# A change to a kernel

A Trainium2 kernel in raw Bass for eight cores. Each change is traced through the code before it is run; then its result is given, and at the end why.

## The inputs

From the reference program:

~~~python
D_MODEL = 1024
BATCH = 1
SEQ = 512
DEPTH = 1
N_META = 16
D_RNN = D_MODEL
N_RNN_BLOCKS = 4
RNN_BLOCK = D_RNN // N_RNN_BLOCKS
CONV_WIDTH = 4
LRU_C = 8.0
POOL_WINDOWS = (2, 4, 8, 16)
N_POOL_GROUPS = len(POOL_WINDOWS)
D_POOL = D_MODEL // 2
POOL_GROUP = D_POOL // N_POOL_GROUPS
N_BRANCH = 2
D_IN_PROJ = 2 * D_RNN + D_POOL + N_BRANCH * D_MODEL
PEER_HEADS = 8
PEER_NKEYS = 128
N_EXPERTS = PEER_NKEYS * PEER_NKEYS
PEER_DK = 256
PEER_HALF = PEER_DK // 2
PEER_TOPK = 16
PEER_TOKENS_PER_STEP = 256
ALPHA = (2.0 * DEPTH) ** 0.25
BETA = (8.0 * DEPTH) ** -0.25
LN_EPS = 1e-5
kernel_name = "hybrid_rglru_pool_peer_deepnorm"
_drawn_inputs = setup_inputs
def setup_inputs(seed: int = 0) -> dict:
    key = jax.random.key(seed)
    ks = jax.random.split(key, 26)
    f32 = jnp.float32
    nrm = lambda k, shape, scale: jax.random.normal(k, shape, f32) * scale
    L = DEPTH
    u_a = jax.random.uniform(ks[11], (L, D_RNN), f32, minval=0.9, maxval=0.999)
    a_base = u_a ** (1.0 / LRU_C)
    return {
        "x": nrm(ks[0], (BATCH, SEQ, D_MODEL), 1.0),
        "meta": nrm(ks[1], (N_META, D_MODEL), 1.0),
        "ln_in_g": 1.0 + nrm(ks[2], (D_MODEL,), 0.02),
        "ln_in_b": nrm(ks[3], (D_MODEL,), 0.02),
        "w_in": nrm(ks[4], (L, D_MODEL, D_IN_PROJ), D_MODEL ** -0.5),
        "conv_w": nrm(ks[5], (L, CONV_WIDTH, D_RNN), CONV_WIDTH ** -0.5),
        "conv_b": nrm(ks[6], (L, D_RNN), 0.01),
        "w_rg": nrm(ks[7], (L, N_RNN_BLOCKS, RNN_BLOCK, RNN_BLOCK), RNN_BLOCK ** -0.5),
        "b_rg": nrm(ks[8], (L, N_RNN_BLOCKS, RNN_BLOCK), 0.01),
        "w_ig": nrm(ks[9], (L, N_RNN_BLOCKS, RNN_BLOCK, RNN_BLOCK), RNN_BLOCK ** -0.5),
        "b_ig": nrm(ks[10], (L, N_RNN_BLOCKS, RNN_BLOCK), 0.01),
        "lru_L": jnp.log(a_base) - jnp.log1p(-a_base),
        "w_proj_a": nrm(ks[12], (L, D_RNN, D_MODEL), D_RNN ** -0.5),
        "pool_w": nrm(ks[13], (L, N_POOL_GROUPS, POOL_GROUP, POOL_GROUP), POOL_GROUP ** -0.5),
        "pool_scale": 1.0 + nrm(ks[14], (L, D_POOL), 0.02),
        "w_proj_b": nrm(ks[15], (L, D_POOL, D_MODEL), D_POOL ** -0.5),
        "w_out": nrm(ks[16], (L, D_MODEL, D_MODEL), BETA * D_MODEL ** -0.5),
        "ln1_g": 1.0 + nrm(ks[17], (L, D_MODEL), 0.02),
        "ln1_b": nrm(ks[18], (L, D_MODEL), 0.02),
        "w_q": nrm(ks[19], (L, D_MODEL, PEER_HEADS * PEER_DK), D_MODEL ** -0.5),
        "sub_keys": nrm(ks[20], (L, PEER_HEADS, 2, PEER_NKEYS, PEER_HALF), PEER_HALF ** -0.5),
        "expert_u": nrm(ks[21], (L, N_EXPERTS, D_MODEL), D_MODEL ** -0.5),
        "expert_v": nrm(ks[22], (L, N_EXPERTS, D_MODEL), BETA),
        "ln2_g": 1.0 + nrm(ks[23], (L, D_MODEL), 0.02),
        "ln2_b": nrm(ks[24], (L, D_MODEL), 0.02),
    }
def setup_inputs(seed=0):
    import zlib
    import numpy as np
    out = dict(_drawn_inputs(seed))
    spreads = {}
    factors = {'b_rg': 46.517, 'b_ig': 35.107, 'pool_scale': 3.332, 'ln2_g': 8.487, 'ln2_b': 8.286}
    for name, (base, spread) in spreads.items():
        noise = np.random.default_rng([zlib.crc32(name.encode()), seed]).standard_normal(out[name].shape)
        drawn = base * np.exp(spread * noise) if base else spread * noise
        out[name] = __import__('jax').numpy.asarray(drawn.astype(out[name].dtype))
    for name, factor in factors.items():
        out[name] = (out[name] * factor).astype(out[name].dtype)
    return out
~~~

## The kernel

This version passes the check below. Parts that the changes do not touch are left out, as marked.

~~~python
from contextlib import ExitStack
import concourse.bass as bass
from concourse import mybir
F32 = mybir.dt.float32
F32R = mybir.dt.float32r
U32 = mybir.dt.uint32
ALU = mybir.AluOpType
ACT = mybir.ActivationFunctionType
AX_X = mybir.AxisListType.X
CORES = 8
P = 128
D = 1024
HD = D // 2
META = 16
N = 512
OWN = N // CORES
SEQ = META + N
C = D // P
# ... lines 19 to 21 left out
PW = OWN + 16
# ... lines 23 to 28 left out
EPS = 1e-5
LRU_C = 8.0
NEG = -3.0e38
# ... lines 32 to 42 stand in the diff
BUFS = 8
PIECES = ((0,), (1,), (2, 3))
HEAD_COLS = 2 * P
# ... lines 46 to 54 stand in the diff
STREAM = ([("gr", 0), ("gr", 1), ("rnn", 0), ("gr", 2), ("rnn", 1)] + [("gr", k) for k in range(3, C)]
          + logits(0) + logits(1) + [("rnn", m) for m in range(2, 5)] + [("xp", k) for k in range(C // 2)] + logits(2)
# ... lines 57 to 70 stand in the diff
        self.eng, self.sem, self.n = eng, sem, 0
    def done(self, ins):
        ins.then_inc(self.sem, 1)
        self.n += 1
    def wait(self):
        self.eng.wait_ge(self.sem, self.n)
def layer(nc, xs_d, ln_d, par_d, ident_d, pair_d, sel_d, iota_d, poolw_d, wgr_d, wgl_d, wxp_d, wrnn_d,
# ... lines 78 to 84 left out
    def place(name, shape, dt, cursor=top):
        t = nc.alloc_sbuf_tensor_at(name, shape, dt, offset=cursor[0])
        cursor[0] += size(shape)
        assert cursor[0] <= nc.sbuf_usable_end, (name, cursor[0] - nc.sbuf_usable_end)
        return t
    ring = place("ring", [P, RING, D], F32)
    ident = place("ident", [P, P], F32)
    alpha_ident = place("alpha_ident", [P, P], F32)
    pair = place("pair", [P, P], F32)
    sel2 = place("sel2", [P, OWN], F32)
    iota = place("iota", [P, TOPK], F32)
    par = place("par", [P, NPAR], F32)
    halfb = place("halfb", [P, 2 * C], F32)
# ... lines 98 to 108 stand in the diff
    gr = place("gr", [P, HD], F32)
# ... lines 110 to 112 left out
    tha = place("tha", [P, HD], F32)
    thb = place("thb", [P, HD], F32)
# ... lines 115 to 129 left out
    at_a = r[0]
# ... lines 131 to 136 stand in the diff
    IT = place("IT", [P, 4, SEQ], F32, r)
# ... lines 138 to 140 left out
    htok = place("htok", [P, NT - 1, D], F32, at_x)
    def tile_rows(t):
        rows = TILES[t][1]
        return htown[0:rows, :] if t == OWN_TILE else htok[0:rows, t - 1, :]
    h32 = place("h32", [P, 2, C, P], F32, at_m)
    assert at_x[0] <= at_a and at_m[0] <= at_a + 8 * SEQ * 4
    def transposed_rows(t):
        rows = TILES[t][1]
        return ht32[:, :, PW - OWN:PW] if t == OWN_TILE else h32[:, (t - 1) % 2, :, 0:rows]
    r = [region]
    wo = place("wo", [P, C, D], F32, r)
# ... lines 152 to 157 stand in the diff
    q = place("q", [P, D], F32, r)
    qt = place("qt", [P, D], F32, r)
    final = place("final", [P, HD], F32, r)
    xn = place("xn", [P, HD], F32, r)
    S2 = place("S2", [P, 2, KEYS], F32, r)
    sv = place("sv", [P, 2, TOPK], F32, r)
    si = place("si", [P, 2, TOPK], U32, r)
    sif = place("sif", [P, 2, TOPK], F32, r)
# ... lines 166 to 179 left out
    z = place("z", [P, SLOTS], F32, r)
# ... lines 181 to 187 stand in the diff
        ps = ctx.enter_context(nc.psum_tensor("ps", [P, 8, 512], F32))
        def sem(name):
# ... lines 190 to 203 stand in the diff
        gr_ready, gelt_done, gelt_ready, th_ready = (
            sem(s) for s in ("gr_ready", "gelt_done", "gelt_ready", "th_ready"))
# ... lines 206 to 213 stand in the diff
            sem(s) for s in ("thb_ready", "mrg_ready", "mgt_done", "mgt_act", "mgt_dve"))
        pst_ready, pst_done, nvar_ready, nsd_ready, xn_ready, h1_ready = (
            sem(s) for s in ("pst_ready", "pst_done", "nvar_ready", "nsd_ready", "xn_ready", "h1_ready"))
        h1t_done, h1t_act, h1t_dve, q_done, q_ready, qt_done, qt_ready, s_ready = (
            sem(s) for s in ("h1t_done", "h1t_act", "h1t_dve", "q_done", "q_ready", "qt_done", "qt_ready", "s_ready"))
        idx_ready, ce_ready, cexp_done = sem("idx_ready"), sem("ce_ready"), sem("cexp_done")
        uv_in = [sem(f"uv_in{s}") for s in range(BUFS)]
        last_v_in = [sem(f"last_v_in{i}") for i in range(SPLIT_SLOTS)]
        z_ready, gz_ready, diag_ready, v_used = (
            sem(s) for s in ("z_ready", "gz_ready", "diag_ready", "v_used"))
        first_done, out_ready, out_stored = sem("first_done"), sem("out_ready"), sem("out_stored")
        X_BANK, RI_BANK = (0, 1), (2, 3, 4)
        TR_BANK = ((6, 7), (2, 3), (4, 5), (2, 3), (4, 5))
        GR_BANK, GELT_BANK, GLA_BANK, GLB_BANK = 7, (7, 5), 6, 7
# ... lines 228 to 234 stand in the diff
            return ring_in[ring_slot(name)], 16 * (POS[name] // RING + 1)
        def multiplied(kind):
            return used, max(CONSUMED[name] for name in STREAM if name[0] == kind)
        def rnn_multiplied(m):
            kind, k = RNN[m]
            return (x_done, X_AT[(k, 1)] + 1) if kind == "x" else (ri_done, 8 * k + 8)
        block = ctx.enter_context(nc.Block())
        @block.sync
        def _(sp):
# ... lines 244 to 255 left out
            def stream(names):
                for name in names:
                    i = POS[name]
                    if i >= RING:
                        last = STREAM[i - RING]
                        sp.wait_ge(rnn_split if last[0] == "rnn" else used, CONSUMED[last])
                    sp.dma_start(ring[:, i % RING, :], source(name)).then_inc(ring_in[i % RING], 16)
            def rows_in(k):
                row, rows = TILES[k]
                sp.dma_start(tile_rows(k), xs_d[row:row + rows, :]).then_inc(x_in[k], 16)
# ... lines 266 to 271 left out
            stream(STREAM[7:POS[("xp", 0)]])
# ... lines 273 to 286 stand in the diff
            pool.wait_ge(x_done, len(X_UNITS))
            for k in range(C):
# ... lines 289 to 302 stand in the diff
                if j == 1 or j and j % 8 == 0:
# ... lines 304 to 306 left out
                if j < SLOTS - SPLIT_SLOTS:
                    G.indirect_dma_start(uv[:, j % BUFS, :], None, uv_d,
# ... lines 309 to 318 left out
        def _(pe):
            mm = nc.tensor.matmul
# ... lines 321 to 324 left out
            def halves(bank, stationary, tile, start, stop):
                for half in range(2):
                    last = mm(ps[half * OWN:(half + 1) * OWN, bank, :], stationary,
                              tile[:, half * HD:(half + 1) * HD], start=start, stop=stop)
                return last
# ... lines 330 to 361 left out
            def keep_warm(times, bank):
                for _ in range(times):
                    nc.tensor.transpose(ps[:, bank, 0:P], ident[:, :], ident[:, :])
            def x_unit(c, half):
# ... lines 366 to 371 left out
                for k in range(C):
# ... lines 373 to 375 left out
                    last = three(out, whi[:, m % 2, w], wlo[:, m % 2, w], ht_hi[:, k, cols], ht_lo[:, k, cols],
# ... lines 377 to 381 left out
            def gates_of(n):
# ... lines 383 to 385 left out
                for o in range(4):
                    for half in range(2):
# ... lines 388 to 390 left out
                        cols = SPAN[half]
                        for kc in range(2):
                            at = (o // 2) * 512 + kc * 256 + (o % 2) * P
                            x = (2 * n + kc) % 4
                            last = three(ps[:, RI_BANK[u % len(RI_BANK)], 0:cols.stop - cols.start],
# ... lines 396 to 416 left out
            pe.wait_ge(ht_split, 2 * NT)
# ... lines 418 to 422 left out
            x_chunk(2)
# ... lines 424 to 429 stand in the diff
                    pe.wait_ge(*ring_full(name))
                for g in range(POOL_GROUPS):
                    if k == 0:
                        pe.wait_ge(pooled_ready, g + 1)
                    col = (k % 2) * HD + g * P
                    last = mm(ps[g % 2 * OWN:(g % 2 + 1) * OWN, XP_BANK, g // 2 * P:(g // 2 + 1) * P], pooled[g][:, k, :],
                              ring[:, ring_slot(name), col:col + P], start=k == 0 and g < 2, stop=k == C - 1 and g >= 2)
                if k % 2 == 1:
                    last.then_inc(used, 1)
# ... lines 439 to 444 left out
            pe.wait_ge(pool_in, 16)
            pe.wait_ge(poolt_ready, 1)
            for g in range(POOL_GROUPS):
# ... lines 448 to 453 stand in the diff
            gates_of(2)
# ... lines 455 to 460 left out
            pe.wait_ge(ri_evac, 4 * C)
# ... lines 462 to 467 left out
            for c in range(C):
                pe.wait_ge(ya_ready, c + 1)
# ... lines 470 to 473 left out
            for b in range(2):
                pe.wait_ge(mrg_ready, b + 1)
                for j in (2 * b, 2 * b + 1):
                    last = mm(merged_out(j), tha[:, j * P:(j + 1) * P], ident[:, :], start=False, stop=j % 2 == 1)
                last.then_inc(mgt_done, 1)
            def chunk_of(t):
                def rows(k):
                    at = (k % 4) * P + (k // 4) * OWN
                    return t[:, at:at + OWN]
                return rows
# ... lines 484 to 519 stand in the diff
                for i, rd in enumerate(rounds):
                    for p in range(2):
                        for half in range(2):
                            key = (4 * half + 2 * (rd % 2) + p) * KEYS
                            query = (2 * rd + p) * P + half * OWN
# ... lines 525 to 534 stand in the diff
                    pe.wait_ge(last_v_in[j - SLOTS + SPLIT_SLOTS], 16)
                for part, bank in enumerate(F_BANK):
                    for half in range(2):
                        at = D + half * HD + part * QUARTERS
                        last = mm(ps[half * OWN:(half + 1) * OWN, bank, 0:QUARTERS], diag[:, j % 2, :],
                                  uv[:, j % BUFS, at:at + QUARTERS], start=False, stop=j == SLOTS - 1)
                    if part == 0 and j == SLOTS - 1:
# ... lines 542 to 548 stand in the diff
        def _(act):
            S_ = nc.scalar
            ch = Steps(act, act_step)
            S_.dma_start(ident[:, :], ident_d).then_inc(ident_in, 16)
# ... lines 553 to 560 stand in the diff
                    act.wait_ge(ht_split, 2 * (SPLIT_ORDER.index(t - 2) + 1))
                act.wait_ge(tr_done, 2 * t + 1)
                for c in range(C // 2):
                    ins = S_.activation(transposed_rows(t)[:, c, :], ps[:, TR_BANK[t][0], c * P:c * P + rows],
                                        ACT.Identity, bias=par[:, BIN + c:BIN + c + 1], scale=par[:, GIN + c:GIN + c + 1])
                ins.then_inc(rows_act, 1)
            def weight_high(m):
# ... lines 568 to 570 left out
                S_.activation(whi[:, m % 2, :], ring[:, ring_slot(("rnn", m)), :], ACT.Copy).then_inc(rnn_hi, 1)
            def rows_high(t, parts=range(2)):
                row, rows = TILES[t]
# ... lines 574 to 578 left out
            def x_out(c, half):
                u, cols = X_AT[(c, half)], SPAN[half]
# ... lines 581 to 583 left out
                S_.activation(xrp[:, c % 2, CONV - 1 + cols.start:CONV - 1 + cols.stop],
# ... lines 585 to 593 stand in the diff
            rows_high(1, (0,))
# ... lines 595 to 598 left out
            rows_high(OWN_TILE)
# ... lines 600 to 611 left out
            S_.activation(gr[:, :], ps[:, GR_BANK, :], ACT.Gelu_apprx_tanh).then_inc(gr_ready, 1)
# ... lines 613 to 615 left out
            def xc_high(c):
                act.wait_ge(conv_done, c + 1)
                if c >= 4:
                    act.wait_ge(ri_done, 8 * ((c - 4) // 2) + 8)
                S_.activation(xc_hi[:, c % 4, :], X[:, c, :], ACT.Copy).then_inc(xc_hi_done, 1)
            def gates_out(n, outputs=range(4)):
                if n >= 2:
                    act.wait_ge(mm_done, 2 * n - 2)
                    act.wait_ge(gi_done, 2 * n - 2)
                for o in outputs:
                    for half in range(2):
                        u = 8 * n + 2 * o + half
                        act.wait_ge(ri_done, u + 1)
                        b = (o // 2) * C + 2 * n + o % 2
                        cols = SPAN[half]
                        S_.activation((RT, IT)[o // 2][:, (2 * n + o % 2) % 4, cols],
                                      ps[:, RI_BANK[u % len(RI_BANK)], 0:cols.stop - cols.start], ACT.Tanh,
                                      bias=halfb[:, b:b + 1], scale=0.5).then_inc(ri_evac, 1)
            def decayed(c):
                act.wait_ge(ri_evac, 8 * (c // 2) + 2 * (c % 2) + 2)
# ... lines 636 to 653 stand in the diff
            def mixed_out():
                act.wait_ge(mixt_done, 1)
                for g in range(POOL_GROUPS):
                    S_.activation(mixt[:, g, :], ps[:, MIXT_BANK, g * OWN:(g + 1) * OWN], ACT.Copy,
                                  scale=par[:, PSC + g:PSC + g + 1]).then_inc(mixt_ready, 1)
# ... lines 659 to 676 left out
            weight_high(6)
# ... lines 678 to 683 stand in the diff
            act.wait_ge(poolt_done, 1)
            S_.activation(poolt[:, :, :].rearrange("p g t -> p (g t)"), ps[:, POOLT_BANK, 0:POOL_GROUPS * OWN],
                          ACT.Copy).then_inc(poolt_ready, 1)
# ... lines 687 to 713 left out
            decayed(6)
# ... lines 715 to 721 stand in the diff
            act.wait_ge(*multiplied("gla"))
            S_.activation(tha[:, :], ps[:, GLA_BANK, :], ACT.Tanh, scale=0.5).then_inc(th_ready, 1)
            act.wait_ge(*multiplied("glb"))
            S_.activation(thb[:, :], ps[:, GLB_BANK, :], ACT.Tanh, scale=0.5).then_inc(th_ready, 1)
            act.wait_ge(mgt_done, 1)
            S_.activation(mgt[:, 0:QUARTERS], ps[:, MGT_BANK[0], 0:QUARTERS], ACT.Copy, scale=0.5).then_inc(mgt_act, 1)
            def half_deviation(n):
                act.wait_ge(nvar_ready, n + 1)
# ... lines 730 to 739 stand in the diff
                act.wait_ge(*multiplied(f"q{n}"))
# ... lines 741 to 746 stand in the diff
            weights_exp(0)
            for j in range(SLOTS):
                if j in RETRIEVE_AT:
                    weights_exp(RETRIEVE_AT[j])
                act.wait_ge(z_ready, j + 1)
                S_.activation(gz[:, j:j + 1], z[:, j:j + 1], ACT.Gelu_apprx_tanh).then_inc(gz_ready, 1)
            half_deviation(1)
        @block.vector
        def _(dve):
# ... lines 756 to 761 stand in the diff
            def row_stats(t):
                rows = TILES[t][1]
                dve.wait_ge(x_in[t], 16)
# ... lines 765 to 780 stand in the diff
                                ALU.subtract).then_inc(rnn_split, 1)
            def rows_low(t):
                row, rows = TILES[t]
                for b in range(2):
                    dve.wait_ge(ht_hi_done, 2 * SPLIT_ORDER.index(t) + b + 1)
                    chunks = slice(b * C // 2, (b + 1) * C // 2)
                    V.tensor_tensor(ht_lo[:, chunks, row:row + rows], transposed_rows(t)[:, chunks, :],
                                    ht_hi[:, chunks, row:row + rows].bitcast(F32), ALU.subtract).then_inc(ht_split, 1)
            def transposed(t):
                rows = TILES[t][1]
                dve.wait_ge(tr_done, 2 * t + 2)
                for c in range(C // 2, C):
                    ins = V.tensor_scalar(transposed_rows(t)[:, c, :],
                                          ps[:, TR_BANK[t][1], (c - C // 2) * P:(c - C // 2) * P + rows],
# ... lines 795 to 810 stand in the diff
            weight_low(1)
            row_stats(3)
            row_norm(3)
            row_stats(4)
            transposed(3)
            row_norm(4)
# ... lines 817 to 819 left out
            dve.wait_ge(ident_in, 16)
            V.tensor_scalar(alpha_ident[:, :], ident[:, :], ALPHA, None, ALU.mult).then_inc(alpha_ready, 1)
            dve.wait_ge(rows_act, NT + 1)
            before, own = ht32, ht32[:, :, PW - OWN:]
# ... lines 824 to 874 left out
            def xc_low(c):
                dve.wait_ge(xc_hi_done, c + 1)
                V.tensor_tensor(xc_lo[:, c % 4, :], X[:, c, :], xc_hi[:, c % 4, :].bitcast(F32), ALU.subtract)\
                    .then_inc(xc_split, 1)
            def gated_input(c):
                dve.wait_ge(ri_evac, 8 * (c // 2) + 4 + 2 * (c % 2) + 2)
                dve.wait_ge(xc_split, c + 1)
# ... lines 882 to 888 stand in the diff
                    .then_inc(mm_done, 1)
            def recurrence(c):
                dve.wait_ge(mult_done, c + 1)
                dve.wait_ge(gi_done, c + 1)
                ch.done(V.tensor_tensor(X[:, c, :], X[:, c, :], M[:, c % 4, :], ALU.mult))
# ... lines 894 to 897 left out
                at = (c % 4) * P + (c // 4) * OWN
                V.scalar_tensor_tensor(yat[:, c, :], M[:, c % 4, SEQ - OWN:SEQ], 0.5, gelt[:, at:at + OWN], ALU.mult,
                                       ALU.mult)\
                    .then_inc(ya_ready, 1)
            dve.wait_ge(par_in, 16)
# ... lines 903 to 930 left out
# ... lines 931 to 941 stand in the diff
            dve.wait_ge(*multiplied("yb"))
            V.scalar_tensor_tensor(thb[:, :], thb[:, :], 1.0, ps[:, YB_BANK, :], ALU.add, ALU.mult).then_inc(thb_ready, 1)
            dve.wait_ge(*multiplied("ya"))
            for half in range(2):
                cols = slice(half * QUARTERS, (half + 1) * QUARTERS)
                V.scalar_tensor_tensor(tha[:, cols], tha[:, cols], 1.0, ps[:, YA_BANK, cols], ALU.add, ALU.mult)\
                    .then_inc(mrg_ready, 1)
            dve.wait_ge(mgt_done, 2)
            V.tensor_scalar(mgt[:, QUARTERS:], ps[:, MGT_BANK[1], 0:QUARTERS], 0.5, None, ALU.mult).then_inc(mgt_dve, 1)
            def whole_stats(n):
                st = nstat[:, n, :]
                ch.wait()
                V.bn_aggr(st[:, 0:2], stats[:, n, 0:6 * (n + 1)]).then_inc(pst_ready, 1)
# ... lines 955 to 964 left out
            dve.wait_ge(o_done, 1)
            ch.done(V.bn_stats(stats[:, 0, 0:6], ps[:, O_BANK, :]))
            whole_stats(0)
            inverse_deviation(0)
            for half in range(2):
# ... lines 970 to 986 stand in the diff
                ch.done(V.tensor_scalar(cd[:, 0, :], ci[:, at:at + 8], bits, None, ALU.logical_shift_right))
                ch.done(V.tensor_scalar(cd[:, 1, :], ci[:, at:at + 8], n - 1, None, ALU.bitwise_and))
# ... lines 989 to 1004 left out
                if rd * TOPK + at + 8 == SLOTS:
                    own = slice(8 - SPLIT_SLOTS, 8)
# ... lines 1007 to 1019 left out
            def retrieve(rd):
                n = [rd in rounds for rounds in PIECES].index(True)
                at = 2 * (rd - PIECES[n][0])
# ... lines 1023 to 1084 left out
                    .then_inc(diag_ready, 1)
# ... lines 1086 to 1092 stand in the diff
                    weigh(RETRIEVE_AT[j])
# ... lines 1094 to 1100 left out
            ch.done(V.bn_stats(stats[:, 1, 0:6], ps[:, F_BANK[0], 0:QUARTERS]))
# ... lines 1102 to 1118 stand in the diff
    import numpy as np
# ... lines 1120 to 1122 left out
    def columns(v):
        return np.asarray(v).reshape(-1, P).T
# ... lines 1125 to 1128 left out
    def query_tiles(rounds):
        heads = np.asarray(w_q)[0].reshape(C, P, 2, ROUNDS, HEAD_COLS)[:, :, :, list(rounds)]
        per = 2 // len(rounds)
        return heads.reshape(C // per, per, P, D // per).transpose(0, 2, 1, 3).reshape(C // per, P, D)
    w = np.asarray(w_in)[0]
    n_pool = POOL_GROUPS * P
# ... lines 1135 to 1141 stand in the diff
    halves = np.arange(P) % OWN
    shared = {
        "ln_d": np.stack([np.asarray(v).reshape(2, HD) for v in (ln1_g, ln1_b, ln2_g, ln2_b)], axis=1)
        .reshape(2, 4 * HD),
# ... lines 1146 to 1165 left out
        rows = META + OWN * (core + 1)
# ... lines 1167 to 1176 left out
    out = nc.dram_tensor("out_d", (OWN, D), F32, kind="ExternalOutput")
# ... lines 1178 to 1180 left out
~~~

## The check

Each version is built for the chip and then run in the instruction-level simulator with its race detector on. The run must end, and the outputs must be finite and agree with the reference within bounds. A version can fail by a data race, a semaphore race, a deadlock, NaN or inf, wrong values, a read of memory that it has not written, or a refusal by the build. The simulator fills memory that was never written with NaN and refuses most reads of bytes that still belong to an earlier tile. The race detector takes semaphore waits and drains, with what follows from them, as order. Queue order serves between TensorE's matmuls and transposes, except in the row-tile case below; on another engine it does not order a compute instruction's write after an earlier compute instruction's read, whatever the distance. It also counts as data races, when nothing orders them, two engines on one PSUM bank and 32-partition quadrant, reads included; two matmuls from different row tiles of one tiling mode into one bank and quadrant; and two Pool instructions in which different Q7 cores both read or both write the same 16 partitions, the cores being counted from each operand's start partition. A wait on an engine's compute instruction covers its earlier compute instructions. Most reads of SBUF or PSUM bytes last written under another tensor's name are refused, padding included.

## Change 1, to the kernel above

~~~diff
--- before.py
+++ after.py
@@ -32,11 +32,12 @@
 TILES = ((SEQ - OWN, OWN), (0, P), (P, P), (2 * P, P), (3 * P, SEQ - OWN - 3 * P))
 NT = len(TILES)
 OWN_TILE = 0
+SPREAD_TILE = 1
 SPLIT_ORDER = (1, 2, 0, 3, 4)
 SPAN = (slice(0, 2 * P), slice(2 * P, SEQ))
 X_UNITS = [(0, 0), (1, 0), (0, 1), (1, 1)] + [(c, half) for c in range(2, C) for half in range(2)]
 X_AT = {unit: u for u, unit in enumerate(X_UNITS)}
-CW, CB, BR, BI, LL, PSC, GIN, BIN, LG, LB, MASK = 0, 32, 40, 48, 56, 64, 68, 76, 84, 92, 100
+CW, CB, BR, BI, LL, PSC, GIN, BIN, MASK = 0, 32, 40, 48, 56, 64, 68, 76, 84
 RESETS = N // OWN - 1
 NPAR = MASK + RESETS
 RING = 16
@@ -46,9 +47,9 @@
 GLA_FILL = (2, 3, 5, C, C, C)
 GLB_FILL = (0, 0, 0, 4, 6, C)
 RETRIEVE_AT = {6 + TOPK * rd: rd + 1 for rd in range(ROUNDS - 1)}
-WARM = (16, 6, 10, 8)
+WARM = (16, 1, 4, 8)
 SPLIT_SLOTS = 2
-ROW_ORDER = (0, 1, 4, 5, 2, 3, 6, 7)
+OUT_ORDER = (0, 1, 4, 5, 2, 3, 6, 7)
 def logits(fill):
     return [(kind, k) for kind, ends in (("gla", GLA_FILL), ("glb", GLB_FILL))
             for k in range(ends[fill - 1] if fill else 0, ends[fill])]
@@ -57,14 +58,14 @@
           + [("rnn", m) for m in range(5, 8)] + logits(3) + [("rnn", m) for m in range(8, 11)] + logits(4)
           + [("rnn", 11)] + logits(5)
           + [("yb", k) for k in range(POOL_GROUPS)] + [("ya", k) for k in range(C)]
-          + [(f"q{n}", k // (2 // len(PIECES[n]))) for n in range(len(PIECES))
-             for k in ROW_ORDER if k % (2 // len(PIECES[n])) == 0])
+          + [(f"q{n}", k) for n in range(len(PIECES)) for k in range(len(PIECES[n]) * C // 2)])
 POS = {name: i for i, name in enumerate(STREAM)}
 CONSUMED = {}
 for _name in STREAM:
     CONSUMED[_name] = 1 + sum((other[0] == "rnn") == (_name[0] == "rnn") for other in STREAM[:POS[_name]])
 RNN = [("x", 0), ("x", 1), ("x", 2), ("x", 3), ("g", 0), ("x", 4), ("x", 5), ("g", 1), ("x", 6), ("x", 7),
        ("g", 2), ("g", 3)]
+SQUARED = (5, 6, 7)
 RNN_AT = {name: m for m, name in enumerate(RNN)}
 class Steps:
     def __init__(self, eng, sem):
@@ -98,11 +99,14 @@
     lam = place("lam", [P, 12, C], F32)
     stats = place("stats", [P, NT, 12], F32)
     mv = place("mv", [P, NT, 2], F32)
-    veps = place("veps", [P, NT], F32)
+    nmean = place("nmean", [P, 1], F32)
+    ssq = place("ssq", [P, 1], F32)
     sdev = place("sdev", [P, NT], F32)
     rstd = place("rstd", [P, NT], F32)
     nstat = place("nstat", [P, 2, 10], F32)
-    h1 = place("h1", [P, HD], F32)
+    ln1_rows = place("ln1_rows", [P, P], F32)
+    ln1_cols = place("ln1_cols", [P, 2, 2, HD // P], F32)
+    ones = place("ones", [P, OWN], F32)
     eps = place("eps", [P, 1], F32)
     htown = place("htown", [P, D], F32)
     ht32 = place("ht32", [P, C, PW], F32)
@@ -131,6 +135,7 @@
     A = place("A", [P, 4, SEQ], F32, r)
     at_m = [r[0]]
     M = place("M", [P, 4, SEQ], F32, r)
+    squares = place("squares", [P, D], F32, [r[0]])
     at_late = [r[0] + 2 * SEQ * 4]
     RT = place("RT", [P, 4, SEQ], F32, r)
     at_later = [r[0] + 2 * SEQ * 4]
@@ -152,6 +157,7 @@
     assert r[0] <= region + 2 * C * SEQ * 4
     r_after_wo = r
     r = [region]
+    h1 = place("h1", [P, HD], F32, r)
     h1dup = place("h1dup", [P, D], F32, r)
     junk = place("junk", [P, D], F32, r)
     h1t = place("h1t", [P, HD], F32, r)
@@ -181,7 +187,7 @@
     gz = place("gz", [P, SLOTS], F32, r)
     diag = place("diag", [P, 2, OWN], F32, r)
     r = [max(r[0], r_after_wo[0])]
-    lnh = place("lnh", [P, 2, 2, HD], F32, r)
+    ln_rows = place("ln_rows", [P, 2, 2, HD], F32, r)
     keys = place("keys", [P, 2, D], F32, r)
     uv = place("uv", [P, BUFS, 2 * D], F32, r)
     with ExitStack() as ctx:
@@ -190,14 +196,15 @@
             return ctx.enter_context(nc.semaphore(name))
         ring_in = [sem(f"ring_in{s}") for s in range(RING)]
         x_in = [sem(f"x_in{k}") for k in range(NT)]
-        lnh_in, keys_in, wo_in, ident_in, par_in, const_in, pool_in = (
-            sem(s) for s in ("lnh_in", "keys_in", "wo_in", "ident_in", "par_in", "const_in", "pool_in"))
-        o_done, h1dup_in = sem("o_done"), sem("h1dup_in")
+        ln_in, ln1_in, keys_in, wo_in, ident_in, par_in, const_in, pool_in = (
+            sem(s) for s in ("ln_in", "ln1_in", "keys_in", "wo_in", "ident_in", "par_in", "const_in", "pool_in"))
+        o_done, h1dup_done, h1dup_ready = sem("o_done"), sem("h1dup_done"), sem("h1dup_ready")
+        ones_ready, cols_done, cols_ready, spread = sem("ones_ready"), sem("cols_done"), sem("cols_ready"), sem("spread")
         alpha_ready = sem("alpha_ready")
         used = sem("used")
         rnn_hi, rnn_split = sem("rnn_hi"), sem("rnn_split")
         dve_step, act_step = sem("dve_step"), sem("act_step")
-        one_ready = sem("one_ready")
+        one_ready, nmean_ready = sem("one_ready"), sem("nmean_ready")
         var_ready, sd_ready, h_ready = sem("var_ready"), sem("sd_ready"), sem("h_ready")
         tr_done, rows_act, rows_dve, ht_hi_done, ht_split = (
             sem(s) for s in ("tr_done", "rows_act", "rows_dve", "ht_hi_done", "ht_split"))
@@ -206,8 +213,9 @@
         lam_e, lam_ready = sem("lam_e"), sem("lam_ready")
         x_done, x_evac, conv_done, xc_hi_done, xc_split = (
             sem(s) for s in ("x_done", "x_evac", "conv_done", "xc_hi_done", "xc_split"))
-        ri_done, ri_evac, gi_done, a2_done, mm_done, mult_done, ya_ready = (
-            sem(s) for s in ("ri_done", "ri_evac", "gi_done", "a2_done", "mm_done", "mult_done", "ya_ready"))
+        ri_done, ri_evac, gi_done, a_done, th_done, a2_done, mm_done, mult_done, ya_ready = (
+            sem(s) for s in ("ri_done", "ri_evac", "gi_done", "a_done", "th_done", "a2_done", "mm_done", "mult_done",
+                             "ya_ready"))
         pooled_ready, xp_ready, poolt_done, poolt_ready, mixt_done, mixt_ready = (
             sem(s) for s in ("pooled_ready", "xp_ready", "poolt_done", "poolt_ready", "mixt_done", "mixt_ready"))
         thb_ready, mrg_ready, mgt_done, mgt_act, mgt_dve = (
@@ -228,7 +236,11 @@
         XP_BANK, POOLT_BANK, MIXT_BANK, YB_BANK, YA_BANK, O_BANK = 5, 5, 5, 5, 4, 3
         MGT_BANK, PST_BANK, H1T_BANK = (0, 1), (1, 2), (2, 0)
         Q_BANK, QT_BANK, S_BANK, F_BANK = (3, 0, 2), (4, 1, 3), (5, 6, 4), (7, 1)
+        COLS_BANK, LN_BANK, DUP_BANK, WARM_BANK = 7, ((6, 7), (3, 0)), (1, 2), 2
         QUARTERS = HD // 2
+        def ln1_column(i, k):
+            half, j = k // (HD // P), k % (HD // P)
+            return ln1_cols[:, half, i, j:j + 1]
         def ring_slot(name):
             return POS[name] % RING
         def ring_full(name):
@@ -273,14 +285,15 @@
             sp.dma_start(poolw[:, :, :], poolw_d).then_inc(pool_in, 16)
             for constant, source_d in ((pair, pair_d), (sel2, sel_d), (iota, iota_d)):
                 sp.dma_start(constant[:, :], source_d).then_inc(const_in, 16)
+            for half in range(2):
+                sp.dma_start(ln1_rows[half * C:(half + 1) * C, :], ln_d[half, 0:D].rearrange("(c d) -> c d", d=P))\
+                    .then_inc(ln1_in, 16)
             stream(STREAM[POS[("xp", 0)]:])
-            for part in range(2):
-                sp.wait_ge(out_ready, part + 1)
-                for half in range(2):
-                    at = part * QUARTERS
-                    sp.dma_start(out_d[:, half * HD + at:half * HD + at + QUARTERS],
-                                 final[half * OWN:(half + 1) * OWN, at:at + QUARTERS]).then_inc(out_stored, 16)
-            sp.wait_ge(out_stored, 64)
+            sp.wait_ge(out_ready, 1)
+            for half in range(2):
+                sp.dma_start(out_d[:, half * HD:(half + 1) * HD], final[half * OWN:(half + 1) * OWN, :])\
+                    .then_inc(out_stored, 16)
+            sp.wait_ge(out_stored, 32)
         @block.gpsimd
         def _(pool):
             G = nc.gpsimd
@@ -289,14 +302,9 @@
                 G.dma_start(wo[:, k, :], wo_d[k * P:(k + 1) * P, :]).then_inc(wo_in, 16)
             pool.wait_ge(*rnn_multiplied(len(RNN) - 1))
             for half in range(2):
-                G.dma_start(lnh[half * OWN:(half + 1) * OWN, :, :, :].rearrange("p n k d -> p (n k d)"),
-                            ln_d[half:half + 1, :].partition_broadcast(OWN)).then_inc(lnh_in, 16)
+                G.dma_start(ln_rows[half * OWN:half * OWN + 1, :, :, :].rearrange("p n k d -> p (n k d)"),
+                            ln_d[half:half + 1, :]).then_inc(ln_in, 16)
             G.dma_start(keys[:, :, :], keys_d).then_inc(keys_in, 16)
-            pool.wait_ge(h1_ready, 1)
-            for copy in range(2):
-                for half in range(2):
-                    G.dma_start(h1dup[copy * OWN:(copy + 1) * OWN, half * HD:(half + 1) * HD],
-                                h1[half * OWN:(half + 1) * OWN, :]).then_inc(h1dup_in, 16)
             for j in range(SLOTS):
                 if j == 0:
                     pool.wait_ge(idx_ready, 1)
@@ -424,6 +432,8 @@
             x_chunk(3)
             gates_of(0)
             pe.wait_ge(gelt_ready, 2)
+            pe.wait_ge(ln1_in, 32)
+            nc.tensor.transpose(ps[:, COLS_BANK, 0:2 * C], ln1_rows[0:2 * C, :], ident[0:2 * C, 0:2 * C]).then_inc(cols_done, 1)
             for k in range(C):
                 name = ("xp", k // 2)
                 if k % 2 == 0:
@@ -448,6 +458,7 @@
                 last = mm(ps[:, MIXT_BANK, g * OWN:(g + 1) * OWN], poolw[:, g, :], poolt[:, g, :],
                           start=True, stop=True)
             last.then_inc(mixt_done, 1)
+            pe.wait_ge(cols_ready, 1)
             logits_of(3)
             x_chunk(6)
             x_chunk(7)
@@ -484,36 +495,47 @@
             pe.wait_ge(mgt_act, 1)
             pe.wait_ge(wo_in, 16 * C)
             merged_rows = chunk_of(mgt)
-            for k in ROW_ORDER:
-                if k == C // 4:
+            for k in OUT_ORDER:
+                if k == 2:
                     pe.wait_ge(mgt_dve, 1)
-                last = halves(O_BANK, merged_rows(k), wo[:, k, :], False, k == ROW_ORDER[-1])
+                last = halves(O_BANK, merged_rows(k), wo[:, k, :], False, k == OUT_ORDER[-1])
             last.then_inc(o_done, 1)
+            def norm_rows(n, i):
+                for half in range(2):
+                    at = half * OWN
+                    last = mm(ps[at:at + OWN, LN_BANK[n][i], :], ones[at:at + 1, :], ln_rows[at:at + 1, n, i, :],
+                              start=True, stop=True)
+                last.then_inc(spread, 1)
+            pe.wait_ge(ln_in, 32)
+            pe.wait_ge(ones_ready, 1)
+            norm_rows(0, 0)
             keep_warm(WARM[1], S_BANK[0])
             pe.wait_ge(const_in, 48)
             pe.wait_ge(pst_ready, 1)
             mm(ps[:, PST_BANK[0], 0:2], pair[:, :], nstat[:, 0, 0:2], start=True, stop=True).then_inc(pst_done, 1)
+            norm_rows(0, 1)
             keep_warm(WARM[2], S_BANK[0])
             square_transposes(H1T_BANK, xn, h1t_done, ready=xn_ready)
             h1_rows = chunk_of(h1t)
             for n, rounds in enumerate(PIECES):
                 width, at = HEAD_COLS * len(rounds), HEAD_COLS * rounds[0]
-                for k in ROW_ORDER:
+                for k in range(C):
                     per = 2 // len(rounds)
                     if n == 0:
-                        copy = k % (C // 4) + 2 * (k >= C // 2) + 1
-                        pe.wait_ge(h1t_act if k in ROW_ORDER[:C // 2] else h1t_dve, copy)
+                        copy = k % 2 + 2 * (k // (C // 2)) + 1
+                        pe.wait_ge(h1t_dve if k % 4 // 2 else h1t_act, copy)
                     name = (f"q{n}", k // per)
                     if k % per == 0:
                         pe.wait_ge(*ring_full(name))
                     for half in range(2):
                         col = (k % per) * 2 * width + half * width
                         last = mm(ps[half * OWN:(half + 1) * OWN, Q_BANK[n], 0:width], h1_rows(k),
-                                  ring[:, ring_slot(name), col:col + width], start=k == ROW_ORDER[0],
-                                  stop=k == ROW_ORDER[-1])
+                                  ring[:, ring_slot(name), col:col + width], start=k == 0, stop=k == C - 1)
                     if k % per == per - 1:
                         last.then_inc(used, 1)
                 pe.wait_ge(q_ready, n + 1)
+                if n == 1:
+                    pe.wait_ge(h1dup_ready, 2)
                 square_transposes((QT_BANK[n],), q, qt_done, at, 2 * len(rounds), 4)
                 pe.wait_ge(qt_ready, n + 1)
                 pe.wait_ge(keys_in, 16)
@@ -525,10 +547,16 @@
                             last = mm(ps[half * OWN:(half + 1) * OWN, S_BANK[n], (2 * i + p) * KEYS:(2 * i + p + 1) * KEYS],
                                       qt[:, query:query + OWN], keys[:, rd // 2, key:key + KEYS], start=True, stop=True)
                 last.then_inc(s_ready, 1)
-            pe.wait_ge(h1_ready, 1)
+                if n == 0:
+                    pe.wait_ge(h1_ready, 1)
+                    for half in range(2):
+                        own = slice(half * OWN, (half + 1) * OWN)
+                        mm(ps[:, DUP_BANK[half], :], pair[own, :], h1[own, :], start=True, stop=True).then_inc(h1dup_done, 1)
             for part, bank in enumerate(F_BANK):
                 mm(ps[:, bank, 0:QUARTERS], alpha_ident[:, :], h1[:, part * QUARTERS:(part + 1) * QUARTERS],
                    start=True, stop=False)
+            norm_rows(1, 0)
+            norm_rows(1, 1)
             for j in range(SLOTS):
                 pe.wait_ge(diag_ready, j + 1)
                 if j >= SLOTS - SPLIT_SLOTS:
@@ -542,7 +570,7 @@
                         last.then_inc(first_done, 1)
                 last.then_inc(v_used, 1)
                 if SLOTS - 9 < j < SLOTS - 3:
-                    keep_warm(WARM[3], X_BANK[0])
+                    keep_warm(WARM[3], WARM_BANK)
             pe.wait_ge(pst_ready, 2)
             mm(ps[:, PST_BANK[1], 0:2], pair[:, :], nstat[:, 1, 0:2], start=True, stop=True).then_inc(pst_done, 1)
         @block.scalar
@@ -553,8 +581,16 @@
             S_.dma_start(par[:, :], par_d).then_inc(par_in, 16)
             def deviation(t):
                 rows = TILES[t][1]
-                act.wait_ge(var_ready, t + 1)
-                S_.activation(sdev[0:rows, t:t + 1], veps[0:rows, t:t + 1], ACT.Sqrt).then_inc(sd_ready, 1)
+                act.wait_ge(var_ready, max(t, 1))
+                S_.activation(sdev[0:rows, t:t + 1], mv[0:rows, t, 1:2], ACT.Sqrt, bias=eps[0:rows, 0:1]).then_inc(sd_ready, 1)
+            def row_spread(t):
+                act.wait_ge(x_in[t], 16)
+                S_.activation(squares[:, :], tile_rows(t), ACT.Copy, scale=-1.0 / D, accum_out=nmean[:, 0:1])\
+                    .then_inc(nmean_ready, 1)
+                act.wait_ge(nmean_ready, 1)
+                ch.done(S_.activation(squares[:, :], tile_rows(t), ACT.Square, bias=nmean[:, 0:1], accum_out=ssq[:, 0:1]))
+                ch.wait()
+                S_.activation(sdev[:, t:t + 1], ssq[:, 0:1], ACT.Sqrt, bias=eps[:, 0:1], scale=1.0 / D).then_inc(sd_ready, 1)
             def transposed(t):
                 rows = TILES[t][1]
                 if t >= 3:
@@ -585,9 +621,9 @@
                               ps[:, X_BANK[u % 2], 0:cols.stop - cols.start], ACT.Copy).then_inc(x_evac, 1)
             act.wait_ge(one_ready, 1)
             ch.done(S_.activation(lam[:, 11, 1:2], lam[:, 11, 0:1], ACT.Sqrt))
+            deviation(OWN_TILE)
+            row_spread(SPREAD_TILE)
             act.wait_ge(par_in, 16)
-            deviation(OWN_TILE)
-            deviation(1)
             transposed(OWN_TILE)
             transposed(1)
             deviation(2)
@@ -636,18 +672,20 @@
                 if c >= 4:
                     act.wait_ge(ya_ready, c - 3)
                 four = lam[:, 9, c:c + 1]
-                ch.done(S_.activation(A[:, c % 4, :], RT[:, c % 4, :], ACT.Exp, bias=four, scale=four))
+                S_.activation(A[:, c % 4, :], RT[:, c % 4, :], ACT.Exp, bias=four, scale=four).then_inc(a_done, 1)
             def decay_tanh(c):
                 minus = lam[:, 10, c:c + 1]
-                ch.done(S_.activation(M[:, c % 4, :], RT[:, c % 4, :], ACT.Tanh, bias=minus, scale=minus))
+                S_.activation(M[:, c % 4, :], RT[:, c % 4, :], ACT.Tanh, bias=minus, scale=minus).then_inc(th_done, 1)
             def squared_decay(c):
                 eight, rt = lam[:, 8, c:c + 1], RT[:, c % 4, :]
-                ch.wait()
+                act.wait_ge(a_done, c + 1)
+                act.wait_ge(th_done, c + 1)
                 S_.activation(rt, rt, ACT.Exp, bias=eight, scale=eight).then_inc(a2_done, 1)
             def decay(c):
                 decayed(c)
                 decay_tanh(c)
-                squared_decay(c)
+                if c not in SQUARED:
+                    squared_decay(c)
             def multiplier(c):
                 act.wait_ge(mm_done, c + 1)
                 S_.activation(M[:, c % 4, :], M[:, c % 4, :], ACT.Sqrt).then_inc(mult_done, 1)
@@ -678,6 +716,8 @@
             for c in (2, 3):
                 xc_high(c)
             decay(0)
+            act.wait_ge(cols_done, 1)
+            S_.activation(ln1_cols.rearrange("p h i j -> p (h i j)"), ps[:, COLS_BANK, 0:2 * C], ACT.Copy).then_inc(cols_ready, 1)
             act.wait_ge(*multiplied("xp"))
             S_.activation(xp[:, 0:QUARTERS], ps[:, XP_BANK, 0:QUARTERS], ACT.Copy).then_inc(xp_ready, 1)
             decay(1)
@@ -715,7 +755,6 @@
             gates_out(3, (2,))
             decay_tanh(6)
             gates_out(3, (3,))
-            squared_decay(6)
             decay(7)
             for c in range(4, C):
                 multiplier(c)
@@ -730,10 +769,10 @@
                 S_.activation(nstat[:, n, 7:8], nstat[:, n, 6:7], ACT.Sqrt, bias=eps[:, 0:1]).then_inc(nsd_ready, 1)
             half_deviation(0)
             act.wait_ge(h1t_done, 1)
-            for k in ROW_ORDER[:C // 2]:
-                at = k % (C // 2) * P + k // (C // 2) * OWN
+            for k in (0, 1, 4, 5):
+                at = k % 4 * P + k // 4 * OWN
                 S_.activation(h1t[:, at:at + OWN], ps[:, H1T_BANK[0], at:at + OWN], ACT.Identity,
-                              bias=par[:, LB + k:LB + k + 1], scale=par[:, LG + k:LG + k + 1]).then_inc(h1t_act, 1)
+                              bias=ln1_column(1, k), scale=ln1_column(0, k)).then_inc(h1t_act, 1)
             for n, rounds in enumerate(PIECES):
                 cols = slice(HEAD_COLS * rounds[0], HEAD_COLS * (rounds[-1] + 1))
                 width = cols.stop - cols.start
@@ -741,6 +780,11 @@
                 S_.activation(q[:, cols], ps[:, Q_BANK[n], 0:width], ACT.Copy).then_inc(q_ready, 1)
                 act.wait_ge(qt_done, n + 1)
                 S_.activation(qt[:, cols], ps[:, QT_BANK[n], 0:width], ACT.Copy).then_inc(qt_ready, 1)
+                if n == 0:
+                    for half in range(2):
+                        act.wait_ge(h1dup_done, half + 1)
+                        S_.activation(h1dup[:, half * HD:(half + 1) * HD], ps[:, DUP_BANK[half], :], ACT.Copy, scale=2.0)\
+                            .then_inc(h1dup_ready, 1)
             def weights_exp(rd):
                 act.wait_ge(ce_ready, rd + 1)
                 S_.activation(ce[:, rd, :], ce[:, rd, :], ACT.Exp).then_inc(cexp_done, 1)
@@ -756,6 +800,7 @@
             V = nc.vector
             ch = Steps(dve, dve_step)
             V.memset(eps[:, :], EPS)
+            V.memset(ones[:, :], 1.0).then_inc(ones_ready, 1)
             V.memset(lam[:, 11, 0:1], 1.0).then_inc(one_ready, 1)
             ch.done(V.memset(xrp[:, :, 0:CONV - 1], 0.0))
             ch.wait()
@@ -765,16 +810,19 @@
                 for h in range(2):
                     ch.done(V.bn_stats(stats[0:rows, t, 6 * h:6 * h + 6], tile_rows(t)[:, h * HD:(h + 1) * HD]))
                 ch.wait()
-                ch.done(V.bn_aggr(mv[0:rows, t, :], stats[0:rows, t, :]))
-                ch.wait()
-                V.tensor_scalar(veps[0:rows, t:t + 1], mv[0:rows, t, 1:2], EPS, None, ALU.add).then_inc(var_ready, 1)
+                V.bn_aggr(mv[0:rows, t, :], stats[0:rows, t, :]).then_inc(var_ready, 1)
             def row_norm(t):
                 rows, row = TILES[t][1], tile_rows(t)
                 dve.wait_ge(sd_ready, t + 1)
                 ch.done(V.reciprocal(rstd[0:rows, t:t + 1], sdev[0:rows, t:t + 1]))
                 ch.wait()
-                V.tensor_scalar(row, row, mv[0:rows, t, 0:1], rstd[0:rows, t:t + 1], ALU.subtract, ALU.mult)\
-                    .then_inc(h_ready, 1)
+                if t == SPREAD_TILE:
+                    dve.wait_ge(nmean_ready, 1)
+                    centred = V.tensor_scalar(row, row, nmean[:, 0:1], rstd[0:rows, t:t + 1], ALU.add, ALU.mult)
+                else:
+                    dve.wait_ge(var_ready, max(t, 1))
+                    centred = V.tensor_scalar(row, row, mv[0:rows, t, 0:1], rstd[0:rows, t:t + 1], ALU.subtract, ALU.mult)
+                centred.then_inc(h_ready, 1)
             def weight_low(m):
                 dve.wait_ge(rnn_hi, m + 1)
                 V.tensor_tensor(wlo[:, m % 2, :], ring[:, ring_slot(("rnn", m)), :], whi[:, m % 2, :].bitcast(F32),
@@ -795,16 +843,15 @@
                                           par[:, GIN + c:GIN + c + 1], par[:, BIN + c:BIN + c + 1], ALU.mult, ALU.add)
                 ins.then_inc(rows_dve, 1)
             row_stats(OWN_TILE)
-            row_stats(1)
             row_norm(OWN_TILE)
-            row_norm(1)
             dve.wait_ge(par_in, 16)
             transposed(OWN_TILE)
+            row_norm(1)
             row_stats(2)
+            transposed(1)
             row_norm(2)
-            transposed(1)
+            rows_low(1)
             transposed(2)
-            rows_low(1)
             weight_low(0)
             rows_low(2)
             rows_low(OWN_TILE)
@@ -882,7 +929,13 @@
                 V.scalar_tensor_tensor(X[:, c, :], IT[:, c % 4, :], 1.0, X[:, c, :], ALU.add, ALU.mult)\
                     .then_inc(gi_done, 1)
             def squared_multiplier(c):
-                dve.wait_ge(a2_done, c + 1)
+                if c in SQUARED:
+                    dve.wait_ge(a_done, c + 1)
+                    dve.wait_ge(th_done, c + 1)
+                    ch.done(V.tensor_tensor(RT[:, c % 4, :], A[:, c % 4, :], A[:, c % 4, :], ALU.mult))
+                    ch.wait()
+                else:
+                    dve.wait_ge(a2_done, c + 1)
                 starts = A[:, c % 4, 0:N].rearrange("p (m t) -> p m t", t=OWN)[:, 1:1 + RESETS, 0:1]
                 ch.done(V.tensor_tensor(starts, starts, cut.unsqueeze(2), ALU.mult))
                 V.scalar_tensor_tensor(M[:, c % 4, :], RT[:, c % 4, :], 1.0, M[:, c % 4, :], ALU.add, ALU.mult)\
@@ -931,11 +984,13 @@
             xc_low(7)
             recurrence(2)
             recurrence(3)
-            for n in (2, 3):
-                for c in (2 * n, 2 * n + 1):
-                    gated_input(c)
-                for c in (2 * n, 2 * n + 1):
-                    squared_multiplier(c)
+            for c in (4, 5):
+                gated_input(c)
+            for c in (4, 5):
+                squared_multiplier(c)
+            for c in (6, 7):
+                gated_input(c)
+                squared_multiplier(c)
             for c in range(4, C):
                 recurrence(c)
             dve.wait_ge(th_ready, 2)
@@ -970,17 +1025,17 @@
                 cols = slice(half * QUARTERS, (half + 1) * QUARTERS)
                 V.tensor_scalar(xn[:, cols], ps[:, O_BANK, cols], nstat[:, 0, 2:3], nstat[:, 0, 8:9],
                                 ALU.subtract, ALU.mult).then_inc(xn_ready, 1)
+            dve.wait_ge(cols_ready, 1)
             dve.wait_ge(h1t_done, 2)
-            for k in ROW_ORDER[C // 2:]:
-                at = k % (C // 2) * P + k // (C // 2) * OWN
+            for k in (2, 3, 6, 7):
+                at = k % 4 * P + k // 4 * OWN
                 V.tensor_scalar(h1t[:, at:at + OWN], ps[:, H1T_BANK[1], at - QUARTERS:at - QUARTERS + OWN],
-                                par[:, LG + k:LG + k + 1], par[:, LB + k:LB + k + 1], ALU.mult, ALU.add)\
-                    .then_inc(h1t_dve, 1)
-            dve.wait_ge(lnh_in, 32)
+                                ln1_column(0, k), ln1_column(1, k), ALU.mult, ALU.add).then_inc(h1t_dve, 1)
+            dve.wait_ge(spread, 2)
             dve.wait_ge(xn_ready, 2)
-            ch.done(V.tensor_tensor(h1[:, :], xn[:, :], lnh[:, 0, 0, :], ALU.mult))
+            ch.done(V.tensor_tensor(h1[:, :], xn[:, :], ps[:, LN_BANK[0][0], :], ALU.mult))
             ch.wait()
-            V.tensor_tensor(h1[:, :], h1[:, :], lnh[:, 0, 1, :], ALU.add).then_inc(h1_ready, 1)
+            V.tensor_tensor(h1[:, :], h1[:, :], ps[:, LN_BANK[0][1], :], ALU.add).then_inc(h1_ready, 1)
             def decode(rd, at, bits):
                 n = 1 << bits
                 skip = 1 if rd == 0 and at == 0 else 0
@@ -1086,7 +1141,7 @@
             dve.wait_ge(const_in, 48)
             retrieve(0)
             weigh(0)
-            dve.wait_ge(h1dup_in, 64)
+            dve.wait_ge(h1dup_ready, 2)
             for j in range(SLOTS):
                 if j in RETRIEVE_AT:
                     retrieve(RETRIEVE_AT[j])
@@ -1102,17 +1157,15 @@
             dve.wait_ge(v_used, SLOTS)
             ch.done(V.bn_stats(stats[:, 1, 6:12], ps[:, F_BANK[1], 0:QUARTERS]))
             whole_stats(1)
-            dve.wait_ge(lnh_in, 32)
+            dve.wait_ge(spread, 4)
             ch.wait()
             for part, bank in enumerate(F_BANK):
                 cols = slice(part * QUARTERS, (part + 1) * QUARTERS)
                 ch.done(V.scalar_tensor_tensor(final[:, cols], ps[:, bank, 0:QUARTERS], nstat[:, 1, 2:3],
-                                               lnh[:, 1, 0, cols], ALU.subtract, ALU.mult))
+                                               ps[:, LN_BANK[1][0], cols], ALU.subtract, ALU.mult))
             inverse_deviation(1)
-            for part in range(2):
-                cols = slice(part * QUARTERS, (part + 1) * QUARTERS)
-                V.scalar_tensor_tensor(final[:, cols], final[:, cols], nstat[:, 1, 8:9], lnh[:, 1, 1, cols],
-                                       ALU.mult, ALU.add).then_inc(out_ready, 1)
+            V.scalar_tensor_tensor(final[:, :], final[:, :], nstat[:, 1, 8:9], ps[:, LN_BANK[1][1], :],
+                                   ALU.mult, ALU.add).then_inc(out_ready, 1)
 def kernel(x, meta, ln_in_g, ln_in_b, w_in, conv_w, conv_b, w_rg, b_rg, w_ig, b_ig, lru_L,
            w_proj_a, pool_w, pool_scale, w_proj_b, w_out, ln1_g, ln1_b, w_q, sub_keys,
            expert_u, expert_v, ln2_g, ln2_b):
@@ -1135,7 +1188,7 @@
     seq = np.concatenate([np.asarray(meta), np.asarray(x)[0]])
     cw = np.asarray(conv_w)[0].reshape(CONV, C, P).transpose(2, 1, 0).reshape(P, C * CONV)
     params = np.concatenate([cw, columns(conv_b), columns(b_rg), columns(b_ig), columns(lru_L),
-                             columns(pool_scale), columns(ln_in_g), columns(ln_in_b), columns(ln1_g), columns(ln1_b)], axis=1)
+                             columns(pool_scale), columns(ln_in_g), columns(ln_in_b)], axis=1)
     wx = stationary(w[:, 0:D])
     gw = np.stack([np.asarray(w_rg)[0], np.asarray(w_ig)[0]], axis=1)
     wg = gw.reshape(4, 2, 2, P, 256).transpose(0, 3, 1, 2, 4).reshape(4, P, D)
~~~

### Trace

1. Hunks, in diff order.
- Constants: `SPREAD_TILE`, `SQUARED`, `OUT_ORDER`, `WARM`; LG/LB leave `par`, MASK moves to 84; q tiles stream in natural order.
- Placement: `nmean`, `ssq`, `ln1_rows`, `ln1_cols`, `ones`, `squares` (at RT's bytes); `h1` moves onto wo's bytes; `lnh` becomes `ln_rows`.
- Semaphores: `ln_in`, `ln1_in`, `h1dup_done`, `h1dup_ready`, `ones_ready`, `cols_*`, `spread`, `nmean_ready`, `a_done`, `th_done`. Banks: COLS 7, LN ((6,7),(3,0)), DUP (1,2), WARM 2.
- SP: loads ln1_rows; waits one `out_ready`, then `out_stored` 32. Pool: loads single rows; the h1dup DMAs go.
- PE: columns transpose, `norm_rows`, h1dup matmuls, natural q order.
- ACT: `row_spread`, a/th semaphores, column copy, h1dup copies.
- DVE: tile 1 statistics dropped, squares for c=5..7, h1 and the final norm read gains from PSUM.
- Host: the ln1 columns leave `params`.

2. Ring. A one-round piece has 4 tiles, `k // per` = 0,0,1,1,2,2,3,3; the two-round piece has 8. PE increments `used` in that order, which agrees with CONSUMED. Positions before ("xp",0) are 0..15 (10 for gr plus two rnn, 2+1 logits, 3 rnn), so the SP reaches the `ln1_in` DMAs without a slot wait. PE's `wait_ge(ln1_in, 32)` can be met.

3. Params: 32+8·4 = 64 for PSC, +4 = 68 for GIN, 76 for BIN, 84 for MASK. The concatenation has the same columns.

4. ln1 columns. `ln_d[half, 0:D]` is gain half then bias half; row half·8+i·4+j of ln1_rows becomes column h,i,j after the transpose. `ln1_column(i,k)` uses half k//4, j=k%4: correct. Input is 16 partitions, output [128,16] fp32. Bank 7 was read as GELT, and PE waits `gelt_ready` 2. The next writer is glb at fill 3 (GLB_FILL first three are 0), behind `cols_ready`. ACT reads its own ln1_cols later; `act.wait_ge(a_done, 2)` in decay(1) covers the copy. DVE waits `cols_ready`.

5. Tile 1 statistics. Can var_ready counts slip? Tile 0 gives 1, tile 2 gives 2, 3 gives 3; waits are `max(t,1)` = 1, 2, 3, 4. sd_ready: 1 from tile 0, 2 from row_spread, 3 from tile 2. Copy scaled by -1/D accumulates the negative mean, Square adds that bias, Sqrt takes ssq/D + eps; row_norm adds nmean. Squares' rewrite waits `nmean_ready`, ssq's read waits on ch. DVE overwrites the row only after sd_ready 2. `squares` takes 4096 bytes of RT, under the 4224 where at_late starts, and h32 (8192) fits in M (8448). eps was memset before one_ready's instruction, and ACT waited on that.

6. rows_low(1) now precedes DVE transposed(2). It needs ACT's two high parts of tile 1, which need DVE transposed(1), issued already. ACT lines 595-598 are left out; ht_hi_done's order puts tile 1 before tile 2, so the printed lines show no cycle.

7. Decay. For c=5, DVE waits a_done 6 and th_done 6, writes RT[1]=A[1]², then ch.wait, then scales the reset starts of A. Both ACT reads of RT[1] are finished. exp(four(1+r))² equals exp(eight(1+r)) as eight is twice four by the names (lam lines unseen). For c=6, gated_input needs ri_evac 30, met after gates_out(3,(2,)); th_done 7 follows; c=7 needs 32. gates_out(3) needs mm_done 4 and gi_done 4, both earlier. No cycle.

8. norm_rows(0). ones[at:at+1] times one ln row: K=1, M=64, N=512, output partitions at..at+63. The row tiles 0 and 64 write different quadrants. Banks 6 and 7 were last read by the two tanhs, covered through th_ready 2 and mrg_ready. ln_in 32 and ones_ready 1 are waited. DVE reads bank 6, then bank 7 in another instruction, each with an SBUF operand: legal. PE's next writes there, S_BANK[1]=6 and F_BANK 7, follow `h1_ready`.

9. Does h1's move damage wo? h1 follows xn, which follows o_done, the last wo read. The max() offset for ln_rows cannot be formed, since lines 166-179 are missing.

10. h1dup. pair[own,:] times h1[own,:] with K=64 gives both copies; scale 2.0 fits a pair matrix of 0.5 entries (its lines are unseen). Banks: 1 held the PST result, read before xn; 2 held H1T[0], read before h1t_act 4. QT_BANK[1]=1 waits `h1dup_ready` 2, and Q_BANK[2]=2 comes later. ACT copies between qt 0 and q 1, and PE does not wait for them before q 1's matmuls, so no cycle appears. DVE's dot products wait for 2.

11. norm_rows(1) writes banks 3 and 0. QT_BANK[2]=3 was read before qt_ready 3, Q_BANK[1]=0 before q_ready 2; PE waited both. keep_warm now uses bank 2, so bank 0's row survives. DVE waits spread 4; PE issues two per norm.

12. Final norm, operand legality. The new instruction is `V.scalar_tensor_tensor(final[:, cols], ps[:, bank, 0:QUARTERS], nstat[:, 1, 2:3], ps[:, LN_BANK[1][0], cols], ...)`. Its first tensor is PSUM bank 7 (then 1), its second PSUM bank 3. Formerly the second was `lnh`, in SBUF. The Trainium skill's PSUM page allows a VectorE instruction at most one tensor input from PSUM: given two, trn2 reads the second as zeros and reports no error. The exemption for pointer scalars covers nstat only, and nothing copies bank 3 to SBUF. No semaphore touches this.

13. Consequence on those terms: (f - mean)·0 = 0 for both parts. The last instruction has one PSUM tensor (bank 0) and gives 0·rstd + bias. Every output row becomes ln2_b. The gain, 1+noise, is multiplied by 8.487, so the lost term is of order 8: far outside any bound, and finite.

14. Output. final has one out_ready and two DMAs reach 32. Both halves are written before the increment.

15. Weighing. Orders, banks and counts close. The one fault is the two PSUM tensor operands in step 12, certain on every schedule. The skill describes silent zeros, not a refusal, so wrong values are the first forecast. A builder check on the operands would make it a refusal instead, and a simulator that reads both operands would let it pass; the printed lines decide neither.

Verdict before the run: it gives wrong values (chance of passing: 21 in 100).

### Result

The version was refused by the build.

~~~text
AssertionError: scalar_tensor_tensor: in0 and in1 cannot both be in PSUM; an instruction reads at most one non-scalar input from PSUM (copy one to SBUF first)
  line 1231, in kernel: layer(nc, *[give(name) for name in names], out.ap())
  line 798, in layer: @block.vector
  line 1164, in _: ch.done(V.scalar_tensor_tensor(final[:, cols], ps[:, bank, 0:QUARTERS], nstat[:, 1, 2:3],
~~~

## Trying a fix

Step 12 found this fault. The message's in0 is `ps[:, bank, 0:QUARTERS]` and its in1 is `ps[:, LN_BANK[1][0], cols]`, bank 3, in the call at line 1164. The build refuses the pair. The gain must reach SBUF first, and the still unused `final` can hold it.

~~~diff
--- before.py
+++ after.py
@@ -1159,9 +1159,10 @@
             whole_stats(1)
             dve.wait_ge(spread, 4)
+            ch.done(V.tensor_copy(final[:, :], ps[:, LN_BANK[1][0], :]))
             ch.wait()
             for part, bank in enumerate(F_BANK):
                 cols = slice(part * QUARTERS, (part + 1) * QUARTERS)
                 ch.done(V.scalar_tensor_tensor(final[:, cols], ps[:, bank, 0:QUARTERS], nstat[:, 1, 2:3],
-                                               ps[:, LN_BANK[1][0], cols], ALU.subtract, ALU.mult))
+                                               final[:, cols], ALU.subtract, ALU.mult))
             inverse_deviation(1)
             V.scalar_tensor_tensor(final[:, :], final[:, :], nstat[:, 1, 8:9], ps[:, LN_BANK[1][1], :],
~~~

Each final instruction now has one PSUM tensor. The copy follows `spread` 4, and the existing `ch.wait()` covers it before the in-place products, a pattern `M` already uses. No space or semaphore is added, and the extra `dve_step` is counted by `Steps`. The risk is a second fault behind the build refusal, such as the moved `h1`, the unseen placements or the `pair` entries behind `scale=2.0`. A pass is likely. Chance of passing: 84 in 100.

The patched version passed the check.

The pass confirms that the two PSUM inputs were the only obstacle for the check; the patched version was not run on a chip. The patch cures the fault and keeps the gain row's matmul in bank 3. "The gain must reach SBUF first" was too strong: copying the sums to SBUF instead would also leave one PSUM tensor in each call. "Still unused" for `final` guessed at left-out lines.

## Why change 1 failed

The deciding rule is that a VectorE instruction takes at most one tensor input from PSUM, pointer scalars and the inputs of `max_index` and `match_replace` not counted. The Trainium skill's PSUM page states it, and the builder asserts it when the call is made. Before the change the gain was `lnh[:, 1, 0, cols]` in SBUF, so only the sum came from PSUM. The other new PSUM gain reads pair `ps` with `xn`, `h1` or `final` in SBUF, and are legal.

On a chip. The build refuses this version, so no program exists and nothing reaches a chip.

The trace in hindsight. Step 12 found the instruction, both banks and the limit. The wrong turn is in step 15: "The skill describes silent zeros, not a refusal, so wrong values are the first forecast." It took the skill's account of the silicon as an account of the check, and left a builder check as a mere alternative. The check lists a refusal by the build among its failures, and the limit is visible from the operands alone. Step 13's values describe a run that never took place.

Step 8 calls the first gain reads legal, which the patched version bears out. Step 6 leaned on an order inside left-out lines, and the pass shows no cycle. Step 10 inferred entries of 0.5 in `pair` from the scale of 2.0, and the pass is consistent with it. The trace named no second fault, and the pass shows none for this check.

To carry over. When a change moves an operand from SBUF to PSUM, check every VectorE instruction that reads it for a second tensor input already in PSUM. If there is one, and the instruction is not `max_index` or `match_replace`, forecast a refusal by the build, even where a page describes silent zeros.
